# A change to a kernel

A Trainium2 kernel in raw Bass. Each change is traced through the code before it is run; then its result is given, and at the end why.

## The inputs

From the reference program:

~~~python
D_MODEL = 1024
BATCH = 1
SEQ = 256
DEPTH = 2
N_MIXERS = 2
NORM_EPS = 1e-6
GDN_K_HEADS = 8
GDN_V_HEADS = 16
GDN_HEAD_K = 128
GDN_HEAD_V = 128
GDN_CONV = 4
GDN_CHUNK = 64
GDN_QK = GDN_K_HEADS * GDN_HEAD_K
GDN_V = GDN_V_HEADS * GDN_HEAD_V
GDN_CONV_DIM = 2 * GDN_QK + GDN_V
GDN_PROJ = GDN_CONV_DIM + GDN_V + 2 * GDN_V_HEADS
SC_WIDTH = 2 * D_MODEL
SC_CONV = 3
SC_PROJ = 4 * SC_WIDTH
N_GDN_LAYERS = (DEPTH + 1) // 2
N_SC_LAYERS = DEPTH // 2
DEPTH_2 = 1
RET_HEADS = D_MODEL // 256
RET_QK_DIM = D_MODEL
RET_V_DIM = 2 * D_MODEL
RET_HEAD_QK = RET_QK_DIM // RET_HEADS
RET_HEAD_V = RET_V_DIM // RET_HEADS
RET_CHUNK = 128
ROPE_BASE = 10000.0
GN_EPS = 1e-5
CONV_DIM = D_MODEL
CONV_WIDTH = 31
LN_EPS = 1e-5
RMS_EPS = 1e-6
IN_SPLITS = (RET_QK_DIM, RET_QK_DIM, RET_V_DIM, RET_V_DIM, CONV_DIM, CONV_DIM, CONV_DIM, D_MODEL, D_MODEL)
IN_WIDTH = sum(IN_SPLITS)
_drawn_inputs = setup_inputs
def setup_inputs(seed=0):
    out = dict(first_inputs(seed))
    for name, value in second_inputs(seed + 1).items():
        if name != "x":
            out[name + "_2"] = value
    return out
def setup_inputs(seed=0):
    import zlib
    import numpy as np
    out = dict(_drawn_inputs(seed))
    spreads = {}
    factors = {'b_ada_2': 4.65,
     'pre_norm_g_2': 8.0,
     'conv_b_2': 23.637,
     'conv_ln_g_2': 8.0,
     'conv_ln_b_2': 42.948,
     'post_norm_g_2': 8.0}
    for name, (base, spread) in spreads.items():
        noise = np.random.default_rng([zlib.crc32(name.encode()), seed]).standard_normal(out[name].shape)
        drawn = base * np.exp(spread * noise) if base else spread * noise
        out[name] = __import__('jax').numpy.asarray(drawn.astype(out[name].dtype))
    for name, factor in factors.items():
        out[name] = (out[name] * factor).astype(out[name].dtype)
    return out
~~~

## The kernel

This version passes the check below. Parts that the changes do not touch are left out, as marked.

~~~python
import math
from contextlib import ExitStack
import numpy as np
import concourse.bass as bass
from concourse import mybir
F32 = mybir.dt.float32
F32R = mybir.dt.float32r
I32 = mybir.dt.int32
ACT = mybir.ActivationFunctionType
ALU = mybir.AluOpType
AX_X = mybir.AxisListType.X
P = 128
SEQ = 256
NT = SEQ // P
D = 1024
KT = D // P
KH2 = KT // 2
# ... lines 18 to 22 left out
GQK, GV = KH * HD, VH * HD
GCONV = 4
GQKV = 2 * GQK + GV
# ... lines 26 to 28 left out
CW = 31
# ... lines 30 to 34 left out
NB = P // BS
QKV = [4, 5, 6, 7, 0, 1, 2, 3] + list(range(8, 16))
# ... lines 37 to 42 stand in the diff
          ("zret", 8), ("zconv", 4), ("gates", 8), ("ret_out", 8), ("conv_out", 4), ("w_out", 4)]
# ... lines 44 to 49 stand in the diff
FIRST = {}
COUNT = dict(PHASES)
_g = 0
for _n, _c in PHASES:
    FIRST[_n] = _g
    _g += _c
CHUNKS = _g
ADA = 3
# ... lines 58 to 60 left out
V_PRE, V_PRE2, V_BADA, V_CB, V_LG, V_LB, V_C, V_SC = 0, 16, 24, 48, 56, 64, 72, 80
# ... lines 62 to 64 left out
def build(nc, x_in, pre_norm_w, post_norm_w, gdn_w_in, gdn_conv_w, gdn_A_log, gdn_dt_bias, gdn_norm_w, gdn_w_out,
# ... lines 66 to 68 left out
    with ctx:
        def sem(name):
            return ctx.enter_context(nc.semaphore(name))
# ... lines 72 to 74 left out
        def at(name, offset, shape, dt=F32):
# ... lines 76 to 81 left out
        def new(name, shape, dt=F32):
            n = 4
            for s in shape[1:]:
                n *= s
            return at(name, room(n), shape, dt)
        K = 1024
        o_raw = top[0]
        raw = [new(f"w_raw{s}", [P, KT, CC]) for s in range(RING)]
        w_hi = [new(f"w_hi{s}", [P, KH2, CC], F32R) for s in range(4)]
        w_lo = [new(f"w_lo{s}", [P, KH2, CC], F32R) for s in range(4)]
        x = new("x", [P, NT, D])
        o_hT, o_yT, o_ada, o_ar = room(16 * K), room(32 * K), room(8 * K), room(64 * K)
        hT_hi, hT_lo = at("hT_hi", o_hT, [P, KT, SEQ], F32R), at("hT_lo", o_hT + 8 * K, [P, KT, SEQ], F32R)
        yT_hi, yT_lo = at("yT_hi", o_yT, [P, 2 * KT, SEQ], F32R), at("yT_lo", o_yT + 16 * K, [P, 2 * KT, SEQ], F32R)
        ada = [at(f"ada{s}", o_ar + (44 + 4 * s) * K, [P, D]) for s in range(ADA)]
        ada_sum = at("ada_sum", o_ar + 32 * K, [P, ADA, D])
        const = new("const", [P, C_LOW + 1, P])
        ident, ones = const[:, C_ID, :], const[:, C_ONE, :]
        o_row = room(4 * K)
        row = at("row", o_row, [P, D])
        nw_col = new("nw_col", [P, 1])
        par = new("par", [P, 4, P])
# ... lines 104 to 110 left out
        acols = new("acols", [P, 4])
        mod = new("mod", [P, 3 * KT])
# ... lines 113 to 119 stand in the diff
        xn = at("xn", o_ar, [P, NT, D])
        hx = at("hx", o_ar + 8 * K, [P, KT, SEQ])
        junk = at("junk", o_ar + 8 * K, [P, NT, D])
        vecs = at("vecs", o_ada + 4 * K, [P, 4, P])
        qkvT = at("qkvT", o_ar, [P, 4 * KT, SEQ])
        zo = at("zo", o_ar + 32 * K, [P, NT, GV])
        PT = at("PT", o_ar + 48 * K, [P, NT, VH, P])
# ... lines 127 to 138 left out
        S = [qkvT[:, 0:VH, 0:P], S1[:, :, :]]
# ... lines 140 to 176 left out
        psum = ctx.enter_context(nc.psum_tensor("psum", [P, 8, 512], F32))
        def bank(b, inner=SEQ):
            return psum[:, b, :].rearrange("p (a n) -> p a n", n=inner)
        raw_ready = [sem(f"raw_ready{s}") for s in range(RING)]
        hi_ready, lo_ready = sem("hi_ready"), sem("lo_ready")
        half_done = sem("half_done")
        bank_free = sem("bank_free")
# ... lines 184 to 194 left out
        y_ready, post_rstd = sem("y_ready"), sem("post_rstd")
# ... lines 196 to 228 left out
        yT_turned, yhi_ready, y_op_ready = sem("yT_turned"), sem("yhi_ready"), sem("y_op_ready")
        sc_u_ready, sc_v0, sc_step, sc_z_ready = (
            sem(n) for n in ("sc_u_ready", "sc_v0", "sc_step", "sc_z_ready"))
        mod_done, mod_ready, gain2_ready = sem("mod_done"), sem("mod_ready"), sem("gain2_ready")
# ... lines 233 to 242 left out
        chi_ready, cop_ready, mg_ready, mhi_ready, mop_ready = (
            sem(n) for n in ("chi_ready", "cop_ready", "mg_ready", "mhi_ready", "mop_ready"))
# ... lines 245 to 247 left out
        block = ctx.enter_context(nc.Block())
# ... lines 249 to 251 left out
        t_dram = nc.dram_tensor("t_scratch", (P, BS * BS), F32, kind="Internal").ap()
        s_dram = nc.dram_tensor("s_scratch", (P, BS * BS), F32, kind="Internal").ap()
# ... lines 254 to 259 stand in the diff
            else:
                with eng.Fori(0, n) as i:
                    step(i)
# ... lines 263 to 266 left out
        def over(ap, rows, n):
            return ap.rearrange("p (a n) -> p a n", n=1).to_broadcast([rows, ap.shape[-1], n])
        @block.sync
# ... lines 270 to 286 stand in the diff
                            sp.dma_start(ada[j][:, :], w_ada_2[0][bass.ds(i * P, P), j * D:(j + 1) * D]).then_inc(ada_ready[j], 16)
                if with_ada:
                    step(0)
                    start = 1
                if COUNT[name] // 4 - start > 1:
                    with sp.Fori(start, COUNT[name] // 4) as i:
                        step(i)
                else:
                    step(start)
# ... lines 296 to 334 left out
            for g in range(2, FIRST["gdn_out"]):
                if g < 4:
                    chunk(g, g, qkv_cols(g), wait=False)
# ... lines 338 to 344 stand in the diff
                    sp.wait_ge(turned_out, 16)
                    sp.dma_start(nbq[:, :], nb_dram).then_inc(solve_loaded, 16)
                if g in (13, 15, 17, 19):
                    blocks_out_and_in((g - 13) // 2)
            def blocks_home():
                sp.wait_ge(solve_step, 2 * (BS - 1) + 1)
                sp.dma_start(t_dram, Tq[:, :]).then_inc(blocks_out, 16)
                sp.wait_ge(sq_turned, 1)
                sp.dma_start(s_dram, Lq[:, :]).then_inc(turned_out, 16)
                sp.wait_ge(blocks_out, 16 * (NT * NPAIR + 1))
                sp.wait_ge(filled, T_SIDE)
                for b in range(NB - 1):
                    odd = b % 2
                    sp.dma_start(Tc[b * BS:(b + 1) * BS, :, odd * BS:(odd + 1) * BS],
                                 scratch(t_dram, b * BS * BS, [[BS, BS], [NB * BS * BS, NT * VH], [1, BS]])).then_inc(tc_loaded, 16)
                sp.wait_ge(turned_out, 32)
                for c in range(NT):
                    sp.wait_ge(filled, S_BASE + c)
                    for b in range(NB):
                        rows = slice(b * BS, (b + 1) * BS)
# ... lines 365 to 397 stand in the diff
                    sp.wait_ge(x_ready, 2 * NT + t * OUT_PIECES + q + 1)
                    sp.dma_start(out[0, t * P:(t + 1) * P, c], x[:, t, c]).then_inc(out_done, 16)
# ... lines 400 to 402 left out
        def _(pe):
            def product(o, l_hi, l_lo, r_hi, r_lo, start, stop):
                pe.matmul(o, l_hi, r_hi, start=start, stop=False, skip_group_check=True)
                pe.matmul(o, l_hi, r_lo, start=False, stop=False, skip_group_check=True)
                return pe.matmul(o, l_lo, r_hi, start=False, stop=stop, skip_group_check=True)
            def chunk(i, g0, j, b, a_hi, a_lo, k0, channels, part, operand=None):
                o = bank(b)
                if part is None:
                    pe.wait_ge(bank_free, i * 4 + (g0 + j + 1))
                elif part == 0:
                    pe.wait_ge(bank_free, i * 4 + (g0 + j + 2))
                for h in range(2):
                    s = j % 2 * 2 + h
                    if operand is not None:
                        ready, before = operand
                        pe.wait_ge(ready, before + KT // 4 * (h + 1))
                    pe.wait_ge(lo_ready, i * 8 + (2 * (g0 + j) + h + 1))
                    for m in range(2):
                        mine = slice(m * P, (m + 1) * P)
                        for k in range(KH2):
                            ka = k0 + h * KH2 + k
                            first = m == 0 and h == 0 and k == 0 and part != 1
                            last = h == 1 and k == KH2 - 1 and part != 0
                            if channels:
                                mm = product(o[:, m, :], w_hi[s][:, k, mine], w_lo[s][:, k, mine], a_hi[:, ka, :], a_lo[:, ka, :], first, last)
# ... lines 428 to 441 stand in the diff
                            chunk(i, g0, j, (FIRST_BANK.get(name, 0) + j) % 4, a_hi, a_lo, 0, channels, None, operand if j == 0 else None)
                        if beside is not None:
                            beside(4 * i + j)
                        if i_beside is not None:
                            loop_beside(i_beside, j)
# ... lines 447 to 455 stand in the diff
                        step(i)
                    with pe.Fori(0, KT // 4) as i:
                        step(i + (n - KT // 4), i)
                else:
                    loop(pe, COUNT[name] // 4, step)
# ... lines 461 to 469 left out
            pe.transpose(psum[:, 7, 0:2 * KT], vecs[0:2 * KT, 1, :], ident[0:2 * KT, 0:2 * KT]).then_inc(small_turned, 1)
            pe.wait_ge(taps_loaded, 16)
            pe.transpose(psum[:, 3, 0:P], vecs[:, 0, :], ident).then_inc(small_turned, 1)
# ... lines 473 to 504 left out
            def beside_qkv(c):
# ... lines 506 to 531 left out
                if c == 10:
                    pe.wait_ge(nb_ready, 1)
                    pe.wait_ge(e_ready, 4)
                    pe.transpose(psum[0:NT * VH, 6, 0:P], nb[:, :, :].rearrange("p t n -> p (t n)"), ident).then_inc(small_turned, 1)
            phase("qkv", hT_hi, hT_lo, True, operand=(h_ready, 0), beside=beside_qkv)
            def beside_z(c):
# ... lines 538 to 541 left out
                if 1 <= c < 5:
                    pe.wait_ge(qkv_ready, COUNT["qkv"])
# ... lines 544 to 550 left out
                if c == 5:
                    for n in range(2):
                        pe.wait_ge(vb_ready, 7 + n)
# ... lines 554 to 560 stand in the diff
                p, c = GROUPS[n]
                if n == 0:
                    pe.wait_ge(bank_free, 4 + FIRST["gdn_out"])
# ... lines 564 to 642 left out
            def turn_y(q):
                pe.wait_ge(og_ready, q + 1)
                for kp in (2 * q, 2 * q + 1):
                    if kp >= 2:
                        pe.wait_ge(y_op_ready, kp - 1)
# ... lines 648 to 653 left out
            for r in range(ROUNDS):
# ... lines 655 to 660 left out
                    level5_ts(r - 1)
                if 2 <= r < 10:
# ... lines 663 to 678 stand in the diff
            mm.then_inc(mod_done, 1)
            pre_norm(2)
            def gate_rows(c):
                if c == 4:
                    pe.wait_ge(hhi_ready, 3 * (KT // 2))
# ... lines 684 to 689 left out
            def scores(c):
                if c == 0:
                    pe.wait_ge(rp_step, 2 * RH)
                if c < RH:
                    b = psum[:, 4 + c, :]
                    for o, keys, queries in ((b[:, 0:SEQ], slice(0, P), slice(0, SEQ)), (b[:, SEQ:SEQ + P], slice(P, SEQ), slice(P, SEQ))):
# ... lines 696 to 702 stand in the diff
                if c >= 4:
                    pe.wait_ge(gn_ready, c - 3)
                vh = slice(h * RDV, (h + 1) * RDV)
                o = psum[:, 4 + c % 4, :]
                mm = pe.matmul(o, st[:, h, t * P:(t + 1) * P], vt[:, 0, vh], start=True, stop=(t == 0))
# ... lines 708 to 714 stand in the diff
                        pe.wait_ge(rg_ready, NT * RH)
                    if kp >= 4:
                        pe.wait_ge(y_op_ready, 2 * KT + kp - 3)
# ... lines 718 to 723 left out
            def layer_norm(c):
# ... lines 725 to 732 left out
                if c == 2:
# ... lines 734 to 736 left out
                    for n, part in enumerate(rest):
                        mm = pe.matmul(psum[:, 7, 0:SEQ], ones, part, start=(n == 0), stop=(n == len(rest) - 1))
# ... lines 739 to 745 stand in the diff
                if isinstance(i, int) and g0 + 4 * i + j >= CHUNKS:
                    return
                slot = j % RING
                if h == 0:
                    act.wait_ge(raw_ready[slot], i * 16 + 16 * ((g0 + j) // RING + 1))
                act.wait_ge(half_done, i * 8 + (2 * (g0 + j) + h + 1))
                act.activation(w_hi[j % 2 * 2 + h][:, :, :], raw[slot][:, h * KH2:(h + 1) * KH2, :], ACT.Copy).then_inc(hi_ready, 1)
# ... lines 753 to 763 stand in the diff
                            each(i, j, i * 8 + (2 * (g0 + j) + 6))
                if unroll:
                    for i in range(COUNT[name] // 4):
                        step(i)
                else:
                    loop(act, COUNT[name] // 4, step)
            def pre_norm(n, gain=None):
                for t in range(NT):
# ... lines 772 to 775 left out
                    act.activation(junk[:, t, :], x[:, t, :], ACT.Square, scale=D ** -0.5, accum_out=ss[:, t:t + 1]).then_inc(pre_ss, 1)
                    act.wait_ge(pre_ss, NT * n + t + 1)
                    act.activation(ms[:, t:t + 1], ss[:, t:t + 1], ACT.Sqrt, bias=eps_r[:, :]).then_inc(pre_std, 1)
                if n == 0:
                    act.wait_ge(small_ready, 1)
                for kp in range(KT // 2):
# ... lines 782 to 789 left out
                    if n == 0 and kp == KT // 4 - 1:
                        split_hi(0, 0, 0, 0)
                if n == 0:
# ... lines 793 to 809 stand in the diff
            act.wait_ge(cleared, 1)
            act.activation(warm[:, 2:3], eps_r[:, :], ACT.Sqrt)
# ... lines 812 to 840 left out
            for c in range(COUNT["qkv"]):
# ... lines 842 to 865 left out
                if c == 3:
# ... lines 867 to 869 left out
                    act.activation(bg[0:VH, :], psum[0:VH, 6, 0:SEQ], ACT.Sigmoid).then_inc(beta_ready, 1)
                    act.activation(acols[gr, 2:3], acols[gr, 0:1], ACT.Exp).then_inc(gate_a, 1)
                    act.wait_ge(gate_v, 2)
                    act.activation(gl[gr, :], gl[gr, :], ACT.Exp, scale=-1.0).then_inc(gate_a, 1)
                    act.wait_ge(gate_a, 2)
                    act.activation(gs[gr, :], gl[gr, :], ACT.Ln, bias=1.0).then_inc(gate_a, 1)
            silu(COUNT["qkv"] - 1)
            def beside_z(i, j, done):
# ... lines 878 to 885 stand in the diff
                        act.wait_ge(v_turned, n + 1)
                        for a in range(HG):
                            h = HG * q + a
                            v = act.activation(qkvT[:, 2 * KT + h, t * P:(t + 1) * P], bank(5 + n % 2, P)[:, a, :], ACT.Copy, scale=bgt[:, t, h:h + 1])
# ... lines 890 to 908 left out
            def apply(p, stage):
# ... lines 910 to 931 left out
                if stage == 5:
# ... lines 933 to 935 left out
                    act.activation(osq[1][:, :, :], qS[p % 2][:, :, :], ACT.Square).then_inc(osqb_ready, 1)
# ... lines 937 to 940 left out
            def turn_y(q):
                for kp in (2 * q, 2 * q + 1):
                    act.wait_ge(yT_turned, kp + 1)
                    act.activation(yT_hi[:, 2 * kp:2 * kp + 2, :], bank(2 + kp % 2), ACT.Copy, scale=nw_col[:, :]).then_inc(yhi_ready, 1)
            for r in range(ROUNDS):
# ... lines 946 to 950 left out
                if 3 <= r < 11:
                    level6(r - 3)
# ... lines 953 to 960 stand in the diff
                g = FIRST["sc_in"]
                if j == 0:
                    act.wait_ge(half_done, done)
                    act.activation(sc_u[:, :, :], bank(0), ACT.Copy).then_inc(sc_u_ready, 1)
                if j == 2:
                    act.wait_ge(bank_free, i * 4 + (4 + g + 2))
# ... lines 967 to 970 left out
                if j == 3:
                    act.wait_ge(half_done, done)
                    act.activation(sc_z[:, :, :], bank(3), ACT.Silu).then_inc(sc_z_ready, 1)
                    act.wait_ge(bank_free, i * 4 + (4 + g + 4))
                    act.activation(yT_hi[:, bass.ds(i * 2, 2), :], sc_yz[:, :, :], ACT.Copy).then_inc(yhi_ready, 1)
# ... lines 976 to 986 left out
            def glu_each(i, j, done):
                if j % 2 == 0:
                    act.wait_ge(half_done, done)
                    act.activation((glu, rp1)[j // 2][:, :, :], bank(j), ACT.Sigmoid).then_inc(glu_ready, 1)
            chunks("glu", glu_each)
# ... lines 992 to 999 stand in the diff
                    act.wait_ge(half_done, done)
                    act.activation(dst[:, bass.ds(i * 8 + 2 * j, 2), :], bank(j), func).then_inc(bank_free, 1)
                return each
# ... lines 1003 to 1037 left out
            def layer_norm(i, j, done):
                c = 4 * i + j
                if c == 1:
                    for q in range(KT // 2):
                        pair = slice(2 * q, 2 * q + 2)
                        act.wait_ge(xc_ready, q + 1)
                        act.activation(a2[:, pair, :], cv[:, pair, :], ACT.Square).then_inc(a2_ready, 1)
                if c == 3:
                    act.wait_ge(var_done, 1)
                    act.activation(lnm[:, 1, :], psum[:, 7, 0:SEQ], ACT.Sqrt, scale=1.0 / D, bias=eps_n[:, :]).then_inc(ln_step, 1)
                if c == 4:
                    for n in range(KT):
                        act.wait_ge(lns_ready, n // 2 + 1)
                        act.activation(cv[:, n, :], cv[:, n, :], ACT.Silu, scale=par[:, 1, V_LG + n:V_LG + n + 1],
                                       bias=par[:, 1, V_LB + n:V_LB + n + 1]).then_inc(lna_ready, 1)
# ... lines 1053 to 1059 left out
            def merged(i, j, done):
                act.wait_ge(mg_ready, j + 1)
# ... lines 1062 to 1068 stand in the diff
        def _(pool):
            pool.memset(ba_raw[:, :, :], 0.0).then_inc(padded, 1)
# ... lines 1071 to 1073 left out
            pool.tensor_scalar(keep[:, :], const[:, C_LOW, :], -1.0, 1.0, ALU.mult, ALU.add).then_inc(filled, 1)
# ... lines 1075 to 1077 left out
            for n in range(NT * NPAIR):
                p, c = n // NT, n % NT
                mine = PT[:, c, HG * p:HG * (p + 1), :]
                pool.wait_ge(pt_ready, n + 1)
                pool.tensor_tensor(mine, mine, heads(keep[:, :], HG), ALU.mult).then_inc(masked, 1)
            pool.wait_ge(l2_sum, KT)
            pool.wait_ge(qkv_ready, COUNT["qkv"])
# ... lines 1085 to 1109 left out
            pool.tensor_tensor(ln_sum[0][:, :, :], cv[:, 0:2, :], cv[:, 2:4, :], ALU.add).then_inc(ln_sum_step, 1)
            pool.wait_ge(ln_sum_step, 1)
            pool.wait_ge(cv_step, CW * 6)
            pool.tensor_tensor(ln_sum[0][:, :, :], ln_sum[0][:, :, :], cv[:, 4:6, :], ALU.add).then_inc(ln_sum_step, 1)
            pool.wait_ge(a2_ready, 2)
            pool.tensor_tensor(ln_sum[1][:, :, :], a2[:, 0:2, :], a2[:, 2:4, :], ALU.add).then_inc(ln_sum_step, 1)
            pool.wait_ge(ln_sum_step, 3)
            pool.wait_ge(a2_ready, 3)
            pool.tensor_tensor(ln_sum[1][:, :, :], ln_sum[1][:, :, :], a2[:, 4:6, :], ALU.add).then_inc(ln_sum_step, 1)
        @block.vector
        def _(dve):
            def part_lo(o, whole, hi):
                return dve.tensor_tensor(o, whole, hi.bitcast(F32), ALU.subtract)
            def split_lo(g0, i, j, h):
                if isinstance(i, int) and g0 + 4 * i + j >= CHUNKS:
                    return
# ... lines 1126 to 1137 stand in the diff
                            each(i, j, i * 8 + (2 * (g0 + j) + 6))
                if unroll:
                    for i in range(COUNT[name] // 4):
                        step(i)
                elif before_last is not None:
                    loop(dve, COUNT[name] // 4 - 1, step)
                    before_last()
                    step(COUNT[name] // 4 - 1)
                else:
                    loop(dve, COUNT[name] // 4, step)
            def pre_norm(n, gain, shift=None, between=None):
                for t in range(NT):
                    dve.wait_ge(pre_std, NT * n + t + 1)
                    dve.reciprocal(rstd[:, t:t + 1], ms[:, t:t + 1]).then_inc(pre_rstd, 1)
                    dve.wait_ge(pre_rstd, NT * n + t + 1)
                    dve.tensor_scalar(xn[:, t, :], x[:, t, :], rstd[:, t:t + 1], None, ALU.mult).then_inc(xn_ready, 1)
# ... lines 1154 to 1160 left out
                for kp in range(KT // 2):
# ... lines 1162 to 1168 left out
                    else:
                        for k in (2 * kp, 2 * kp + 1):
                            i = dve.scalar_tensor_tensor(out=hT_lo[:, k, :], in0=bank(4 + kp)[:, k % 2, :], scalar=gain(k),
                                                         in1=hT_hi[:, k, :].bitcast(F32), op0=ALU.mult, op1=ALU.subtract)
# ... lines 1173 to 1187 stand in the diff
                dve.tensor_reduce(ss[:, 2:2 + NT], yss[:, :, :], AX_X, ALU.add).then_inc(post_ss, 1)
                dve.wait_ge(post_std, n + 1)
                dve.reciprocal(rstd[:, 2:2 + NT], ms[:, 2:2 + NT]).then_inc(post_rstd, 1)
                dve.wait_ge(post_rstd, n + 1)
                pieces = OUT_PIECES if name == ORDER[-1] else 1
                for t in range(NT):
                    for q in range(pieces):
                        c = slice(q * D // pieces, (q + 1) * D // pieces)
                        dve.scalar_tensor_tensor(out=x[:, t, c], in0=xn[:, t, c], scalar=rstd[:, 2 + t:3 + t], in1=x[:, t, c],
                                                 op0=ALU.mult, op1=ALU.add).then_inc(x_ready, 1)
# ... lines 1198 to 1202 left out
            dve.memset(gain2[:, 0:1], 0.0).then_inc(bank_free, 4)
            dve.memset(gain2[:, 1:2], 0.0).then_inc(half_done, 4)
# ... lines 1205 to 1290 left out
            def solve_op(j, second):
# ... lines 1292 to 1294 left out
                mine = outer[:, 0:n * m].rearrange("p (r c) -> p r c", c=m)
# ... lines 1296 to 1306 left out
            def beside_z(i, j, done):
# ... lines 1308 to 1377 left out
            def turn_y(q):
                for kp in (2 * q, 2 * q + 1):
                    pair = slice(2 * kp, 2 * kp + 2)
                    dve.wait_ge(yhi_ready, kp + 1)
                    dve.scalar_tensor_tensor(out=yT_lo[:, pair, :], in0=bank(2 + kp % 2), scalar=nw_col[:, :], in1=yT_hi[:, pair, :].bitcast(F32),
                                             op0=ALU.mult, op1=ALU.subtract).then_inc(y_op_ready, 1)
            for r in range(ROUNDS):
# ... lines 1385 to 1389 left out
                if 2 <= r < 10:
                    level6(r - 2)
# ... lines 1392 to 1399 stand in the diff
                dve.wait_ge(ada_ready[s], i * 16 + 16)
                dve.wait_ge(ada_used, i * ADA + (s + 1))
                dve.scalar_tensor_tensor(out=ada_sum[:, s, :], in0=ada[s][:, :], scalar=par[:, 1, bass.ds(i + V_C, 1)], in1=ada_sum[:, s, :],
                                         op0=ALU.mult, op1=ALU.add).then_inc(ada_used, 1)
            def sc_each(i, j, done):
# ... lines 1405 to 1407 left out
                if j == 1:
                    ada_rows(i, 1)
                    dve.wait_ge(half_done, done)
                    dve.wait_ge(sc_u_ready, i + 1)
                    dve.tensor_tensor(sc_cu[:, :, :], bank(1), sc_u[:, :, :], ALU.mult).then_inc(bank_free, 2)
                if j == 2:
                    dve.wait_ge(sc_v0, i + 1)
                    n = 0
                    for tap in range(SCONV - 2, -1, -1):
                        s = SCONV - 1 - tap
                        for m in range(2):
# ... lines 1419 to 1421 left out
                            dve.scalar_tensor_tensor(out=o, in0=sc_cu[:, m, 0:SEQ - s],
                                                     scalar=par[:, 1, bass.ds(i * 2 + (V_SC + tap * 16 + m), 1)],
                                                     in1=o, op0=ALU.mult, op1=ALU.add).then_inc(sc_step, 1)
                            n += 1
                    dve.wait_ge(half_done, done)
                    dve.wait_ge(sc_step, i * 4 + 4)
                    dve.tensor_tensor(sc_y[:, :, :], bank(2), sc_v[:, :, :], ALU.mult).then_inc(bank_free, 1)
                if j == 3:
                    dve.wait_ge(sc_z_ready, i + 1)
                    dve.wait_ge(bank_free, i * 4 + (4 + g + 3))
                    dve.tensor_tensor(sc_yz[:, :, :], sc_y[:, :, :], sc_z[:, :, :], ALU.mult).then_inc(bank_free, 1)
                    dve.wait_ge(yhi_ready, i + (KT + 1))
                    pair = bass.ds(i * 2, 2)
                    part_lo(yT_lo[:, pair, :], sc_yz[:, :, :], yT_hi[:, pair, :]).then_inc(y_op_ready, 1)
                    ada_rows(i, 2)
            dve.wait_ge(small_ready, 3)
            chunks("sc_in", sc_each)
            def shift_scale_gate():
                dve.wait_ge(mod_done, 1)
                dve.tensor_tensor(mod[:, :], psum[:, 3, 0:3 * KT], par[:, 1, V_BADA:V_BADA + 3 * KT], ALU.add).then_inc(mod_ready, 1)
                dve.wait_ge(mod_ready, 1)
                dve.scalar_tensor_tensor(out=gain2[:, :], in0=mod[:, KT:2 * KT], scalar=1.0, in1=par[:, 1, V_PRE2:V_PRE2 + KT],
                                         op0=ALU.add, op1=ALU.mult).then_inc(gain2_ready, 1)
                dve.wait_ge(gain2_ready, 1)
            def angles():
# ... lines 1447 to 1478 left out
            def conv_op(pair, tap, e):
                n, step = 2 * pair + e, 2 * CW * pair + 2 * tap + e
                w = par[:, 2 + tap // 16, tap % 16 * KT + n:tap % 16 * KT + n + 1]
                src = aP[:, n, tap:tap + SEQ]
# ... lines 1483 to 1571 left out
            def layer_norm(i, j, done):
# ... lines 1573 to 1592 left out
                if j % 2:
# ... lines 1594 to 1596 left out
                    dve.tensor_tensor(o, bank(j // 2), o, ALU.mult).then_inc(bank_free, 2)
# ... lines 1598 to 1602 left out
            def merged(i, j, done):
                pair = slice(2 * j, 2 * j + 2)
                if j:
                    dve.wait_ge(mop_ready, j)
                dve.wait_ge(half_done, done)
                dve.tensor_tensor(rp2[:, :, :], bank((FIRST_BANK["conv_out"] + j) % 4), gab[:, KT + 2 * j:KT + 2 * j + 2, :], ALU.mult).then_inc(bank_free, 1)
                dve.wait_ge(bank_free, 4 + FIRST["conv_out"] + j + 1)
                dve.tensor_tensor(rp2[:, :, :], rp2[:, :, :], gab[:, pair, :], ALU.add).then_inc(mg_ready, 1)
                dve.wait_ge(mg_ready, j + 1)
                dve.wait_ge(mhi_ready, j + 1)
                part_lo(hT_lo[:, pair, :], rp2[:, :, :], hT_hi[:, pair, :]).then_inc(mop_ready, 1)
# ... lines 1614 to 1621 stand in the diff
        "gdn_w_out", "sc_w_in", "sc_conv_w", "sc_w_out", "c_2", "positions_2", "w_ada_2", "b_ada_2", "pre_norm_g_2",
        "w_in_2", "conv_w_2", "conv_b_2", "conv_ln_g_2", "conv_ln_b_2", "w_ret_out_2", "w_conv_out_2", "w_out_2",
# ... lines 1624 to 1666 left out
~~~

## The check

Each version is built for the chip and then run in the instruction-level simulator with its race detector on. The run must end, and the outputs must be finite and agree with the reference within bounds. A version can fail by a data race, a semaphore race, a deadlock, NaN or inf, wrong values, a read of memory that it has not written, or a refusal by the build. The simulator fills memory that was never written with NaN and refuses most reads of bytes that still belong to an earlier tile.

## Change 1, to the kernel above

~~~diff
--- before.py
+++ after.py
@@ -37,6 +37,8 @@
 GROUPS = [(0, 0), (1, 0), (0, 1), (1, 1), (2, 0), (3, 0), (2, 1), (3, 1)]
 STAGE1 = [4, 6, 8, 10]
 ROUNDS = STAGE1[-1] + 8
+OUT_FROM = ROUNDS - 6
+OUT_SPLITS = [(OUT_FROM, 1, 1), (OUT_FROM + 3, 2, 0), (OUT_FROM + 4, 2, 1), (OUT_FROM + 5, 3, 0)]
 CC = 256
 RING = 4
 PHASES = [("qkv", 16), ("z", 8), ("gdn_out", 8), ("sc_in", 32), ("sc_out", 8), ("glu", 8), ("qk", 8), ("v", 8),
@@ -44,6 +46,7 @@
 ORDER = [name for name, _ in PHASES]
 READ_BY = {name: "act" if name in ("z", "gdn_out", "sc_out", "v", "zret", "zconv", "gates", "w_out") else "dve" for name in ORDER}
 DEEP = ("gdn_out", "sc_out", "ret_out")
+CW2 = 2 * CC
 FIRST_BANK = {"conv_out": 2, "w_out": 2}
 OUT_PIECES = 2
 HANDED = [name for before, name in zip(ORDER, ORDER[1:]) if READ_BY[name] != READ_BY[before]]
@@ -113,7 +116,7 @@
         gain1, gain2 = new("gain1", [P, 2 * KT]), new("gain2", [P, KT])
         eps_r, eps_n = new("eps_r", [P, 1]), new("eps_n", [P, 1])
         warm = new("warm", [P, 3])
-        ss, ms, rstd, yss = new("ss", [P, 4]), new("ms", [P, 4]), new("rstd", [P, 4]), new("yss", [P, NT, D // CC])
+        ss, ms, rstd, yss = new("ss", [P, 4]), new("ms", [P, 4]), new("rstd", [P, 4]), new("yss", [P, NT, D // CW2])
         o_ss, o_rs = new("o_ss", [P, NT, VH]), new("o_rs", [P, NT, VH])
         freq = new("freq", [P, 1])
         gst, gmv, grs, gnm = new("gst", [P, NT, 6]), new("gmv", [P, NT, 2]), new("grs", [P, NT]), new("gnm", [P, NT])
@@ -254,6 +257,8 @@
         nb_dram = nc.dram_tensor("nb_scratch", (P, BS), F32, kind="Internal").ap()
         def scratch(ap, offset, dims):
             return bass.AP(tensor=ap.tensor, offset=offset, ap=dims)
+        def wide(w):
+            return w[:, :, :].rearrange("p k n -> p (k n)").rearrange("p (k n) -> p k n", n=CW2)
         def loop(eng, n, step):
             if n == 1:
                 step(0)
@@ -270,17 +275,20 @@
         def _(sp):
             def cols(w, r0, c, n=CC):
                 return w[r0:r0 + D, bass.ds(c, n)].rearrange("(k p) n -> p k n", p=P)
+            def wide_cols(w, r0, c):
+                return w[r0:r0 + KH2 * P, bass.ds(c, CW2)].rearrange("(k p) n -> p k n", p=P)
             def chunk(g, slot, src, wait=True):
                 if wait:
                     sp.wait_ge(lo_ready, g * 2 - 2 * (RING - 1))
-                sp.dma_start(raw[slot][:, :, :], src).then_inc(raw_ready[slot], 16)
-            def phase(name, where, with_ada=False, start=0):
+                o = raw[slot][:, :, :] if src.shape[-1] == CC else wide(raw[slot])
+                sp.dma_start(o, src).then_inc(raw_ready[slot], 16)
+            def phase(name, where, with_ada=False, start=0, of=cols):
                 g0 = FIRST[name]
                 def step(i):
                     for j in range(4):
                         w, r0, c = where(i, j)
                         g = i * 4 + (g0 + j)
-                        chunk(g, j, cols(w, r0, c))
+                        chunk(g, j, of(w, r0, c))
                         if with_ada and j < ADA:
                             if not isinstance(i, int):
                                 sp.wait_ge(ada_used, i * ADA + (j + 1))
@@ -338,7 +346,8 @@
                 elif g < FIRST["z"]:
                     chunk(g, g % RING, qkv_cols(g))
                 else:
-                    chunk(g, g % RING, cols(gdn_w_in[0], 0, GQKV + (g - FIRST["z"]) * CC))
+                    c = g - FIRST["z"]
+                    chunk(g, g % RING, wide_cols(gdn_w_in[0], c % 2 * (KH2 * P), GQKV + c // 2 * CW2))
                 if g == 16:
                     sp.wait_ge(nbT_ready, 1)
                     sp.dma_start(nb_dram.rearrange("(n b) i -> n (b i)", b=NB), nbT[:, :]).then_inc(turned_out, 16)
@@ -365,33 +374,38 @@
                         sp.dma_start(S[c][rows, :, rows], scratch(s_dram, (c * VH * NB + b) * BS * BS, [[BS, BS], [NB * BS * BS, VH], [1, BS]])).then_inc(s_loaded[c], 16)
             def two_halves(w):
                 return lambda i, j: (w, j % 2 * D, i * 512 + j // 2 * CC)
-            for j in range(4):
+            def two_pieces(w, c0):
+                return lambda i, j: (w, j % 2 * (KH2 * P), i * 1024 + (c0 + j // 2 * CW2))
+            def four_pieces(w):
+                return lambda i, j: (w, j * (KH2 * P), i * CW2)
+            for j in (0, 1, 3, 2):
+                if j == 3:
+                    blocks_home()
                 if j == 2:
-                    blocks_home()
                     sp.wait_ge(vn_ready, NPAIR)
-                chunk(FIRST["gdn_out"] + j, j, cols(gdn_w_out[0], j % 2 * D, j // 2 * CC))
+                chunk(FIRST["gdn_out"] + j, j, wide_cols(gdn_w_out[0], j * (KH2 * P), 0))
             sp.dma_start(row[:, :], post_norm_w[0:1, :].to_broadcast([P, D])).then_inc(row_loaded, 16)
-            phase("gdn_out", two_halves(gdn_w_out[0]), start=1)
+            phase("gdn_out", four_pieces(gdn_w_out[0]), start=1, of=wide_cols)
             sp.wait_ge(y_op_ready, KT)
             phase("sc_in", lambda i, j: (sc_w_in[0], 0, i * CC + (0, 2 * SCW, SCW, 3 * SCW)[j]), with_ada=True)
             sp.wait_ge(x_ready, NT)
             sp.dma_start(row[:, :], post_norm_w[1:2, :].to_broadcast([P, D])).then_inc(row_loaded, 16)
             sp.dma_start(decay[:, :, :], decays).then_inc(decay_loaded, 16)
             sp.dma_start(pos_i[:, :], positions_2.to_broadcast([P, SEQ])).then_inc(rope_loaded, 16)
-            phase("sc_out", two_halves(sc_w_out[0]))
+            phase("sc_out", four_pieces(sc_w_out[0]), of=wide_cols)
             win = w_in_2[0]
             o_k, o_v, o_zr, o_uv, o_ug, o_zc, o_g = 0, 2 * D, 4 * D, 6 * D, 7 * D, 8 * D, 9 * D
             phase("glu", lambda i, j: (win, 0, i * 512 + ((o_uv if j % 2 else o_ug) + j // 2 * CC)))
             sp.wait_ge(x_ready, 2 * NT)
             sp.dma_start(row[:, :], post_norm_g_2[0:1, :].to_broadcast([P, D])).then_inc(row_loaded, 16)
             phase("qk", lambda i, j: (win, 0, i * 1024 + (o_k + j * CC)))
-            phase("v", lambda i, j: (win, 0, i * 1024 + (o_v + j * CC)))
-            phase("zret", lambda i, j: (win, 0, i * 1024 + (o_zr + j * CC)))
+            phase("v", two_pieces(win, o_v), of=wide_cols)
+            phase("zret", two_pieces(win, o_zr), of=wide_cols)
             phase("zconv", lambda i, j: (win, 0, o_zc + j * CC))
             phase("gates", lambda i, j: (win, 0, i * 1024 + (o_g + j * CC)))
             phase("ret_out", two_halves(w_ret_out_2[0]))
             phase("conv_out", lambda i, j: (w_conv_out_2[0], 0, j * CC))
-            phase("w_out", lambda i, j: (w_out_2[0], 0, j * CC))
+            phase("w_out", two_pieces(w_out_2[0], 0), of=wide_cols)
             for t in range(NT):
                 for q in range(OUT_PIECES):
                     c = slice(q * D // OUT_PIECES, (q + 1) * D // OUT_PIECES)
@@ -428,14 +442,43 @@
                             else:
                                 mm = product(o[:, m, :], a_hi[:, ka, mine], a_lo[:, ka, mine], w_hi[s][:, k, :], w_lo[s][:, k, :], first, last)
                     mm.then_inc(half_done, 1)
-            def phase(name, a_hi, a_lo, channels, deep=False, operand=None, beside=None, loop_beside=None, begun=False):
+            def wide_half(g, h, b, a_hi, a_lo, k, start, stop, operand=None):
+                s = g % 2 * 2 + h
+                if operand is not None:
+                    pe.wait_ge(operand[0], operand[1] + k // 2 + h + 1)
+                pe.wait_ge(lo_ready, 2 * g + h + 1)
+                for m in range(NT):
+                    mine = slice(m * P, (m + 1) * P)
+                    for e in range(2):
+                        ka = k + 2 * h + e
+                        mm = product(psum[:, b + m, :], a_hi[:, ka, mine], a_lo[:, ka, mine], wide(w_hi[s])[:, e, :], wide(w_lo[s])[:, e, :],
+                                     start and h == 0 and e == 0, stop and h == 1 and e == 1)
+                mm.then_inc(half_done, 1)
+            def wide_phase(name, a_hi, a_lo, operand=None, beside=None):
+                g0 = FIRST[name]
+                for c in range(COUNT[name]):
+                    g = g0 + c
+                    if c % 2 == 0:
+                        pe.wait_ge(bank_free, g + 2)
+                    for h in range(2):
+                        wide_half(g, h, (FIRST_BANK.get(name, 0) + c - c % 2) % 4, a_hi, a_lo, c % 2 * KH2, c % 2 == 0, c % 2 == 1, operand if c < 2 else None)
+                    if beside is not None:
+                        beside(c)
+            def wide_deep(name, a_hi, a_lo, operand, start=0):
+                g0 = FIRST[name]
+                for c in range(start, COUNT[name]):
+                    if c % 4 == 0:
+                        pe.wait_ge(bank_free, g0 + c // 2 + 2)
+                    for h in range(2):
+                        wide_half(g0 + c, h, c // 4 * 2, a_hi, a_lo, c % 4 * KH2, c % 4 == 0, c % 4 == 3, operand if c < 4 else None)
+            def phase(name, a_hi, a_lo, channels, deep=False, operand=None, beside=None, loop_beside=None):
                 g0 = FIRST[name]
                 if name in HANDED and ORDER[ORDER.index(name) - 1] in DEEP:
                     pe.wait_ge(bank_free, 4 + g0)
                 if deep:
                     pe.wait_ge(*operand)
-                def step(i, i_beside=None, start=0):
-                    for j in range(start, 4):
+                def step(i, i_beside=None):
+                    for j in range(4):
                         if deep:
                             chunk(i, g0, j, j // 2, a_hi, a_lo, j % 2 * KT, channels, j % 2, operand if j == 1 else None)
                         else:
@@ -447,9 +490,6 @@
                 if beside is not None:
                     for i in range(COUNT[name] // 4):
                         step(i)
-                elif begun:
-                    step(0, start=1)
-                    loop(pe, COUNT[name] // 4 - 1, lambda i: step(i + 1))
                 elif loop_beside is not None:
                     n = COUNT[name] // 4
                     with pe.Fori(0, n - KT // 4) as i:
@@ -554,7 +594,7 @@
                         for a in range(HG):
                             mm = pe.transpose(bank(5 + n, P)[:, a, :], qkvT[:, KT + HG * n + a, 0:P], ident)
                         mm.then_inc(k_turned, 1)
-            phase("z", hT_hi, hT_lo, False, beside=beside_z)
+            wide_phase("z", hT_hi, hT_lo, beside=beside_z)
             def halves_of(e):
                 return slice(2 * e * BS, (2 * e + 1) * BS), slice((2 * e + 1) * BS, (2 * e + 2) * BS)
             def level5_w(n):
@@ -663,16 +703,17 @@
                     level6_w(r - 2)
                 if 3 <= r < 11:
                     level6_s(r - 3)
+                if r >= OUT_FROM:
+                    c, h = (r - OUT_FROM) // 2, (r - OUT_FROM) % 2
+                    wide_half(FIRST["gdn_out"] + c, h, 0, yT_hi, yT_lo, c * KH2, c == 0, False, (y_op_ready, 0))
                 for p in range(NPAIR - 1):
                     if r == STAGE1[p] + 7:
                         turn_y(p)
-            pe.wait_ge(y_op_ready, 4)
-            chunk(0, FIRST["gdn_out"], 0, 0, yT_hi, yT_lo, 0, False, 0)
             turn_y(NPAIR - 1)
-            phase("gdn_out", yT_hi, yT_lo, False, deep=True, operand=(y_op_ready, KT // 2), begun=True)
+            wide_deep("gdn_out", yT_hi, yT_lo, (y_op_ready, 0), start=(ROUNDS - OUT_FROM) // 2)
             pre_norm(1)
             phase("sc_in", hT_hi, hT_lo, True, operand=(h_ready, KT // 2))
-            phase("sc_out", yT_hi, yT_lo, False, deep=True, operand=(y_op_ready, KT + KT // 2))
+            wide_deep("sc_out", yT_hi, yT_lo, (y_op_ready, KT))
             pe.wait_ge(ada_used, ADA * (KT + 1))
             for a in range(ADA * KT):
                 mm = pe.matmul(psum[:, 3, a:a + 1], ada_sum[:, a // KT, a % KT * P:(a % KT + 1) * P], ones[:, 0:1], start=True, stop=True)
@@ -696,7 +737,7 @@
                         for d in range(2):
                             mm = pe.matmul(o, qkT[:, KT + 2 * c + d, keys], qkT[:, 2 * c + d, queries], start=(d == 0), stop=(d == 1))
                     mm.then_inc(sco_done, 1)
-            phase("v", hT_hi, hT_lo, False, beside=scores)
+            wide_phase("v", hT_hi, hT_lo, beside=scores)
             def weighted_sums(c):
                 h, t = c // NT, c % NT
                 pe.wait_ge(st_ready, min(RH, c + 1))
@@ -708,7 +749,7 @@
                 if t:
                     mm = pe.matmul(o, st[:, h, SEQ:SEQ + P], vt[:, 1, vh], start=False, stop=True)
                 mm.then_inc(ro_done, 1)
-            phase("zret", hT_hi, hT_lo, False, beside=weighted_sums)
+            wide_phase("zret", hT_hi, hT_lo, beside=weighted_sums)
             def turn_two(c):
                 for kp in (2 * c, 2 * c + 1):
                     if kp == 0:
@@ -739,7 +780,7 @@
                     mm.then_inc(var_done, 1)
             phase("ret_out", yT_hi, yT_lo, True, deep=True, operand=(y_op_ready, 2 * KT + KT // 2), beside=layer_norm)
             phase("conv_out", cT_hi, cT_lo, True, operand=(cop_ready, 0))
-            phase("w_out", hT_hi, hT_lo, False, operand=(mop_ready, 0))
+            wide_phase("w_out", hT_hi, hT_lo, operand=(mop_ready, 0))
         @block.scalar
         def _(act):
             def split_hi(g0, i, j, h):
@@ -753,11 +794,12 @@
             def split_ahead(g0, i, j):
                 split_hi(g0, i, j + 1, 1)
                 split_hi(g0, i, j + 2, 0)
-            def chunks(name, each=None, unroll=False):
+            def chunks(name, each=None, unroll=False, ahead=0):
                 g0 = FIRST[name]
                 def step(i):
                     for j in range(4):
-                        split_ahead(g0, i, j)
+                        if not unroll or 4 * i + j >= ahead:
+                            split_ahead(g0, i, j)
                         if j == 0 and name in HANDED and READ_BY[name] == "act":
                             act.wait_ge(bank_free, 4 + g0)
                         if each is not None:
@@ -793,17 +835,18 @@
                     split_hi(0, 0, 0, 1)
                     split_hi(0, 0, 1, 0)
             def y_squares(n, b, block):
-                act.wait_ge(y_ready, block + (4 * n + 1))
                 for t in range(NT):
-                    i = act.activation(junk[:, t, bass.ds(block * CC, CC)], bank(b)[:, t, :], ACT.Square, scale=D ** -0.5, accum_out=yss[:, t, bass.ds(block, 1)])
+                    act.wait_ge(y_ready, 4 * n + 2 * block + t + 1)
+                    i = act.activation(junk[:, t, block * CW2:(block + 1) * CW2], psum[:, b + t, :], ACT.Square, scale=D ** -0.5,
+                                       accum_out=yss[:, t, block:block + 1])
                 return i
             def post_norm(n):
                 act.wait_ge(post_ss, n + 1)
                 act.activation(ms[:, 2:2 + NT], ss[:, 2:2 + NT], ACT.Sqrt, bias=eps_r[:, :]).then_inc(post_std, 1)
             def y_halves(n):
                 def each(i, j, done):
-                    if j % 2:
-                        y_squares(n, j // 2, i * 2 + j // 2).then_inc(bank_free, 2)
+                    if j == 3:
+                        y_squares(n, 2 * i, i).then_inc(bank_free, 4)
                 return each
             def col(v):
                 return lambda k: par[:, 1, v + k:v + k + 1]
@@ -878,8 +921,9 @@
                 c = 4 * i + j
                 if c < 4:
                     squares(4 + c)
-                act.wait_ge(half_done, done)
-                act.activation(zo[:, :, c * CC:(c + 1) * CC], bank(j), ACT.Silu).then_inc(bank_free, 1)
+                if j % 2:
+                    act.wait_ge(half_done, done)
+                    act.activation(zo[:, :, c // 2 * CW2:(c // 2 + 1) * CW2], psum[:, j - 1:j + 1, :], ACT.Silu).then_inc(bank_free, 2)
                 if 1 <= c < 5:
                     for n in (2 * c - 2, 2 * c - 1):
                         t, q = n // NPAIR, n % NPAIR
@@ -953,8 +997,11 @@
                 for p in range(NPAIR - 1):
                     if r == STAGE1[p] + 7:
                         turn_y(p)
+                for at_r, j, h in OUT_SPLITS:
+                    if r == at_r:
+                        split_hi(FIRST["gdn_out"], 0, j, h)
             turn_y(NPAIR - 1)
-            chunks("gdn_out", y_halves(0))
+            chunks("gdn_out", y_halves(0), unroll=True, ahead=2)
             post_norm(0)
             pre_norm(1, lambda k: gain1[:, KT + k:KT + k + 1])
             def sc_each(i, j, done):
@@ -992,8 +1039,9 @@
             chunks("qk")
             def tokens_out(dst, func):
                 def each(i, j, done):
-                    act.wait_ge(half_done, done)
-                    act.activation(dst[:, :, bass.ds(i * 1024 + j * CC, CC)], bank(j), func).then_inc(bank_free, 1)
+                    if j % 2:
+                        act.wait_ge(half_done, done)
+                        act.activation(dst[:, :, bass.ds(i * 1024 + j // 2 * CW2, CW2)], psum[:, j - 1:j + 1, :], func).then_inc(bank_free, 2)
                 return each
             def channels_out(dst, func):
                 def each(i, j, done):
@@ -1062,7 +1110,8 @@
                 act.activation(hT_hi[:, 2 * j:2 * j + 2, :], rp2[:, :, :], ACT.Copy).then_inc(mhi_ready, 1)
             chunks("conv_out", merged)
             def y_out(i, j, done):
-                y_squares(2, (FIRST_BANK["w_out"] + j) % 4, j).then_inc(bank_free, 1)
+                if j % 2:
+                    y_squares(2, (FIRST_BANK["w_out"] + j - 1) % 4, j // 2).then_inc(bank_free, 2)
             chunks("w_out", y_out)
             post_norm(2)
         @block.gpsimd
@@ -1126,12 +1175,13 @@
                 s = j % 2 * 2 + h
                 dve.wait_ge(hi_ready, i * 8 + (2 * (g0 + j) + h + 1))
                 part_lo(w_lo[s][:, :, :], raw[j % RING][:, h * KH2:(h + 1) * KH2, :], w_hi[s][:, :, :]).then_inc(lo_ready, 1)
-            def chunks(name, each=None, unroll=False, before_last=None):
+            def chunks(name, each=None, unroll=False, before_last=None, ahead=0):
                 g0 = FIRST[name]
                 def step(i):
                     for j in range(4):
-                        split_lo(g0, i, j + 1, 1)
-                        split_lo(g0, i, j + 2, 0)
+                        if not unroll or 4 * i + j >= ahead:
+                            split_lo(g0, i, j + 1, 1)
+                            split_lo(g0, i, j + 2, 0)
                         if j == 0 and name in HANDED and READ_BY[name] == "dve":
                             dve.wait_ge(bank_free, 4 + g0)
                         if each is not None:
@@ -1173,15 +1223,16 @@
                     i.then_inc(h_ready, 1)
                     if n == 0 and kp == KT // 4 - 1:
                         split_lo(0, 0, 0, 0)
-            def y_block(n, b, block, columns):
+            def y_block(n, b, block):
+                columns = slice(block * CW2, (block + 1) * CW2)
                 dve.wait_ge(row_loaded, 16 * (n + 1))
-                w = row[:, columns].rearrange("p (a n) -> p a n", a=1).to_broadcast([P, NT, CC])
-                dve.tensor_tensor(xn[:, :, columns], bank(b), w, ALU.mult).then_inc(y_ready, 1)
+                for t in range(NT):
+                    dve.tensor_tensor(xn[:, t, columns], psum[:, b + t, :], row[:, columns], ALU.mult).then_inc(y_ready, 1)
             def y_halves(n):
                 def each(i, j, done):
-                    if j % 2:
+                    if j == 3:
                         dve.wait_ge(half_done, done)
-                        y_block(n, j // 2, i * 2 + j // 2, bass.ds(i * (2 * CC) + j // 2 * CC, CC))
+                        y_block(n, 2 * i, i)
                 return each
             def post_norm(n, name):
                 dve.wait_ge(bank_free, 4 + FIRST[name] + COUNT[name])
@@ -1392,8 +1443,11 @@
                 for p in range(NPAIR - 1):
                     if r == STAGE1[p] + 7:
                         turn_y(p)
+                for at_r, j, h in OUT_SPLITS:
+                    if r == at_r:
+                        split_lo(FIRST["gdn_out"], 0, j, h)
             turn_y(NPAIR - 1)
-            chunks("gdn_out", y_halves(0))
+            chunks("gdn_out", y_halves(0), unroll=True, ahead=2)
             post_norm(0, "gdn_out")
             pre_norm(1, lambda k: gain1[:, KT + k:KT + k + 1])
             def ada_rows(i, s):
@@ -1614,8 +1668,9 @@
             chunks("conv_out", merged)
             dve.wait_ge(row_mul, 2)
             def y_out(i, j, done):
-                dve.wait_ge(half_done, done)
-                y_block(2, (FIRST_BANK["w_out"] + j) % 4, j, slice(j * CC, (j + 1) * CC))
+                if j % 2:
+                    dve.wait_ge(half_done, done)
+                    y_block(2, (FIRST_BANK["w_out"] + j - 1) % 4, j // 2)
             chunks("w_out", y_out)
             post_norm(2, "w_out")
 _INS = ["x", "pre_norm_w", "post_norm_w", "gdn_w_in", "gdn_conv_w", "gdn_A_log", "gdn_dt_bias", "gdn_norm_w",
~~~

### Trace

1. The diff in order.
- Constants: `OUT_FROM`, `OUT_SPLITS`, `CW2 = 512`; `yss` shrinks to [P, 2, 2]; `wide()` views [P, 8, 256] as [P, 4, 512] and [P, 4, 256] as [P, 2, 512].
- SP: `wide_cols`, the `of=` argument, wide loads for z, gdn_out, sc_out, v, zret and w_out; the first gdn_out chunks go in order 0, 1, 3, 2.
- PE: `wide_half`, `wide_phase`, `wide_deep`; token t goes to PSUM bank b+t. gdn_out chunks 0 to 2 run inside rounds 12 to 17. `begun` is removed.
- ACT: `ahead`, `y_squares` per token, `y_halves` at j == 3, z and `tokens_out` at odd j, `OUT_SPLITS` in the rounds, `y_out` at odd j.
- DVE: the same changes for `split_lo`, `y_block`, `y_halves` and `y_out`.

2. Layout of a wide chunk. `wide_cols` takes 512 rows by 512 columns, which is 4 x 512 floats per partition and equals `raw`'s 8 x 256. Half h splits `raw[slot][:, h*4:(h+1)*4, :]`, 1024 floats, which are wide rows 2h and 2h+1. PE reads `wide(w_hi[s])[:, e, :]` against `ka = k + 2*h + e`. The k tiles match. The moving operand is 512 columns and the output is one full bank, the limit the Trainium skill gives in its PSUM page.

3. Weight addresses. z: rows `c % 2 * 512`, columns `GQKV + c // 2 * 512`; the last, c=7, starts at column offset 1536. gdn_out: rows j*512 up to 1536, columns i*512 for i=0,1. v: i*1024 + j//2*512. w_out: i=0 only, columns 0 and 512. All are in bounds.

4. Start flags. Each m now has its own bank, and `start and h == 0 and e == 0` is true for each m. Do the two tokens clear each other's bits? No: the Trainium skill says in its PSUM page that the zero region is only the bank holding the output.

5. Semaphore arithmetic. FIRST: z 16, gdn_out 24, sc_in 32, sc_out 64, glu 72, v 88, zret 96, w_out 128. `bank_free` starts at 4. z at c=0 waits for 18, and chunks 12 and 13 freed give exactly 18. At c=6 (g=22) the wait is 24, chunks 18 and 19 freed. Frees come as 2 per odd j, 8 in all. w_out at c=0 waits for 130 and uses banks 2 and 3; conv_out's j=0,1 were in those banks, and 4+126=130. Closed.

6. Splits around gdn_out. z ends with halves (24,0), (24,1), (25,0), so `lo_ready` is 51. `OUT_SPLITS` adds (25,1) at r=12, (26,0) at r=15, (26,1) at r=16, (27,0) at r=17. `ahead=2` skips j=0 and j=1, and j=2 resumes with (27,1), (28,0). Each half is split once. `split_hi` for (26,0) needs `half_done` 53, which is PE half 48, at r=12. PE at r=16 needs `lo_ready` 53, given at r=15.

7. Operand waits in the rounds. r=12,13 need `y_op_ready` 1,2, from `turn_y(0)` at r=11. r=14,15 need 3,4, from r=13. r=16,17 need 5,6, from r=15. PE issues each `turn_y` before the round that waits on it, so no cycle shows. `start=(18-12)//2=3`, and c=3 waits for 7 and 8 after `turn_y(3)`.

8. Banks 0 and 1 in the rounds. The GDN solve groups wait for `bank_free` 28, so z has left all the banks. The banks of `apply` and `level6_s` are in left-out lines and are not guessed at.

9. The SP order 0, 1, 3, 2. Chunk 27 no longer waits for `vn_ready`. Whether `raw[3]` shares bytes with a GDN buffer is in left-out lines. Its own slot wait, `lo_ready` 48, covers chunk 23.

10. gdn_out's second block. c=4 to 7 go to banks 2 and 3, where `turn_y` put kp 6 and 7. c=3, h=1 waits for `y_op_ready` 8, after both readers of those banks. The c=4 wait for 28 holds. pre_norm(1) reads banks 4 and up. Closed.

11. Post-norm readers. DVE reads bank b+t and increments `y_ready`; ACT waits for `4*n + 2*block + t + 1` before reading the same bank. n=1, block=1, t=1 waits for 8, the last increment. ACT reads bank b while DVE reads b+1. `bank_free` gains 4 after both ACT reads. These readers are ordered between themselves. `yss` now holds two sums per token, and its reduce follows all frees.

12. `y_squares` now slices with `block * CW2` and no `bass.ds`. gdn_out is unrolled, so `i` is an int. The sc_out calls on ACT and DVE are in left-out lines; whether they unroll cannot be seen.

13. sc_out's second block and what PE does next. `wide_deep("sc_out", ...)` puts c=4..7 in banks `c // 4 * 2` = 2 and 3. The old deep form used `j // 2`, banks 0 and 1 only. The wait at c=4 is `bank_free` 68, satisfied by sc_in. After c=7 PE runs, with no line between:
`pe.wait_ge(ada_used, ADA * (KT + 1))`
`mm = pe.matmul(psum[:, 3, a:a + 1], ada_sum[...], ones[:, 0:1], start=True, stop=True)`
for a = 0 to 23. Bank 3 now holds token tile 1, output columns 512 to 1023, of sc_out.

14. Does the `ada_used` wait protect that bank? It needs 27. `ada_rows(i, s)` waits for `i*3 + s + 1` and increments once, so 24 come from sc_in's eight trips, above a base of 3 which the count 27 implies. DVE issues the last, `ada_rows(7, 2)`, at sc_in's final j=3, before it processes sc_out. The wait is therefore met without any sc_out reader having run.

15. The readers of bank 3. For i=1, DVE waits for `half_done` = 2*71+6 = 148, PE's last sc_out half, then reads bank 2 and then `psum[:, 2 + 1, :]` into `xn`. ACT reads bank 3 after `y_ready`. PE, having issued that last half, goes straight on to write columns 0 to 23 of bank 3. No PE wait names `bank_free`, `y_ready` or `post_ss` before these matmuls; the handed wait on `bank_free` belongs to a `phase` such as glu, and comes later. So a PE write and DVE and ACT reads of the same bank and bytes are unordered. The Trainium skill's PSUM page calls a TensorE write against a reader in one bank and quadrant a collision with wrong data. Values would suffer too, since columns 512 to 535 of token tile 1 would be overwritten by modulation sums.

16. Weighing. Bank 3 after sc_out is unordered on every schedule, and PE's side of it rests on printed lines. Step 12 could end in a build refusal first, and steps 8 and 9 could hold an earlier race, but those rest on unseen lines. The forecast is a race on PSUM bank 3 between the modulation matmuls and the sc_out post-norm reads.

Verdict before the run: it fails with a data race (chance of passing: 5 in 100).

### Result

The version failed with a data race.

~~~text
PsumBankConflict: PSUM bank conflict (core 0): DVE READ(psum) and the earlier PE WRITE(psum) both use PSUM bank 3, partitions 0-31, and nothing orders them: the earlier instruction is PE instruction #3444 and engine DVE is only synchronized with PE instructions through #3433.
Prior Instruction I-3325 :  PE Matmult out=[dt.float32@psum_set+1546:[[4096, 128], [1, 1]]] in=[dt.float32@const_70_set+128:[[384, 128], [1, 1]], dt.float32@ada_sum_69_set+1280:[[3072, 128], [1, 128]]] start_tensor_calc=True stop_tensor_calc=True tile_size=(128, 128) tile_position=(0, 0) 
Current Instruction I-8135 : DVE TensorTensor out=[dt.float32@xn_102_set+1536:[[2048, 128], [1, 512]]] in=[dt.float32@psum_set+1536:[[4096, 128], [1, 512]], dt.float32@row_71_set+512:[[1024, 128], [1, 512]]] op=AluOpType.mult  update:S[y_ready]++1
~~~

## Trying a fix

Step 15 found it: the PE write at psum+1546 is modulation column a=10 of bank 3, and I-8135 is the DVE `y_block` read of psum+1536, 512 columns, into xn+1536, token tile 1. PE needs a wait for sc_out's last bank frees, count 76.

~~~diff
--- before.py
+++ after.py
@@ -716,4 +716,5 @@
             wide_deep("sc_out", yT_hi, yT_lo, (y_op_ready, KT))
             pe.wait_ge(ada_used, ADA * (KT + 1))
+            pe.wait_ge(bank_free, 4 + FIRST["sc_out"] + COUNT["sc_out"])
             for a in range(ADA * KT):
                 mm = pe.matmul(psum[:, 3, a:a + 1], ada_sum[:, a // KT, a % KT * P:(a % KT + 1) * P], ones[:, 0:1], start=True, stop=True)
~~~

`bank_free` reaches 76 only after ACT has squared bank 3, and ACT waits for each DVE `y_ready`, so both readers precede the modulation matmuls. Those reads likely need nothing from `mod_done`; the call of `shift_scale_gate` is left out, and a call before the last `y_block` would deadlock. The later glu phase already waits for the same count. The main risk is a second fault in the wide v, zret or w_out phases, which the race hid. Chance of passing: 80 in 100.

The patched version passed the check.

The pass confirms that the wait orders both readers of bank 3 before the sums, and that the call of `shift_scale_gate`, whose place is in left-out lines, causes no deadlock. The patched version was not run on a chip. The patch cures the fault and keeps the whole change. It gives up only the sums' overlap with sc_out's block 1 reads. No other printed place needs mending.

## Why change 1 failed

The deciding rule is that accesses by two engines to one bank and quadrant must be ordered; it comes from the message and the Trainium skill's PSUM page. Before the change the deep phase used only banks 0 and 1, and its chunk wait at j=2 of the first trip, count 68, covered sc_in's readers of bank 3. A chip would be harmed: overlapping accesses collide, and the sums can overwrite unread columns (not run).

The trace in hindsight. The forecast was right. Steps 13 to 15 decided it: banks 2 and 3 for chunks 4 to 7, the `ada_used` wait met before sc_out is read, and no wait on the readers. Recounted, 68, 27, 24 and 148 hold. The patched version settles the doubts of steps 8, 9 and 12 for the simulator: the bank use in the rounds, the earlier load of chunk 27 and the sc_out calls were left as they are and raised nothing. Those three rested on left-out lines. The second fault that the try named as its main risk did not show.

To carry over. When a phase's accumulation moves to more PSUM banks, list every other user of those banks before, beside and after it, one-off matmuls included, and check that something orders each of them against the phase's writes and reads of the bank. A wait on a user's own operands need not do so.
